# A change to a kernel

A Trainium2 kernel in raw Bass. Each change is traced through the code before it is run; then its result is given, and at the end why.

## The inputs

From the reference program:

~~~python
D_MODEL = 1024
BATCH = 1
SEQ = 256
DEPTH = 2
GRID_W = 64
CTX_LEN = 256
Q_BLOCK = 128
EPS = 1e-6
ROPE_BASE = 10000.0
N_MOD = 6
SC_WIDTH = D_MODEL // 2
SC_IN = 3 * SC_WIDTH
SC_KERNEL = 3
MLA_V = 128
MLA_NOPE = 128
MLA_ROPE = 64
MLA_HEADS = (D_MODEL - SC_WIDTH) // MLA_V
MLA_Q_RANK = 3 * D_MODEL // 8
MLA_KV_RANK = D_MODEL // 4
EVEN_IN = SC_IN + MLA_Q_RANK + MLA_KV_RANK + MLA_ROPE
MLA_SCALE = (MLA_NOPE + MLA_ROPE) ** -0.5
DIFF_WIDTH = 3 * D_MODEL // 4
DIFF_HEAD = 64
DIFF_HEADS = DIFF_WIDTH // (2 * DIFF_HEAD)
DIFF_SCALE = DIFF_HEAD ** -0.5
FNET_WIDTH = D_MODEL - DIFF_WIDTH
FNET_GROUPS = 4
FNET_GROUP_DIM = FNET_WIDTH // FNET_GROUPS
ODD_IN = 3 * DIFF_WIDTH + FNET_WIDTH
D_FF = ((8 * D_MODEL // 3 + 127) // 128) * 128
N_EXPERTS = 8
TOP_K = 2
kernel_name = 'hybrid_diffusion_conv_mla_diffattn_fnet_moe'
_drawn_inputs = setup_inputs
def setup_inputs(seed: int = 0) -> dict:
    key = jax.random.key(seed)
    ks = iter(list(jax.random.split(key, 32)))
    ne, no = (DEPTH + 1) // 2, DEPTH // 2
    D, F, E = D_MODEL, D_FF, N_EXPERTS
    def nrm(shape, std):
        return std * jax.random.normal(next(ks), shape, jnp.float32)
    def gain(shape):
        return 1.0 + nrm(shape, 0.02)
    return {
        'x': nrm((BATCH, SEQ, D), 1.0),
        'c': nrm((BATCH, D), 1.0),
        'ctx': nrm((BATCH, CTX_LEN, D), 1.0),
        'c_ctx': nrm((D,), 1.0),
        'ev_mod_w': nrm((ne, D, N_MOD * D), 0.5 * D ** -0.5),
        'ev_mod_b': nrm((ne, N_MOD * D), 0.02),
        'ev_norm_g': gain((ne, 4, D)),
        'ev_w_in': nrm((ne, D, EVEN_IN), D ** -0.5),
        'ev_conv_w': nrm((ne, SC_KERNEL, SC_WIDTH), SC_KERNEL ** -0.5),
        'ev_q_norm_g': gain((ne, MLA_Q_RANK)),
        'ev_w_uq': nrm((ne, MLA_Q_RANK, MLA_HEADS * (MLA_NOPE + MLA_ROPE)), MLA_Q_RANK ** -0.5),
        'ev_kv_norm_g': gain((ne, MLA_KV_RANK)),
        'ev_w_ukv': nrm((ne, MLA_KV_RANK, MLA_HEADS * (MLA_NOPE + MLA_V)), MLA_KV_RANK ** -0.5),
        'ev_w_out': nrm((ne, D, D), D ** -0.5),
        'ev_ffn_gate': nrm((ne, D, F), D ** -0.5),
        'ev_ffn_up': nrm((ne, D, F), D ** -0.5),
        'ev_ffn_down': nrm((ne, F, D), F ** -0.5),
        'od_mod_w': nrm((no, D, N_MOD * D), 0.5 * D ** -0.5),
        'od_mod_b': nrm((no, N_MOD * D), 0.02),
        'od_norm_g': gain((no, 4, D)),
        'od_w_in': nrm((no, D, ODD_IN), D ** -0.5),
        'od_lambda': nrm((no, 4, DIFF_HEAD), 0.1),
        'od_subln_g': gain((no, 2 * DIFF_HEAD)),
        'od_w_out': nrm((no, D, D), D ** -0.5),
        'od_router': nrm((no, D, E), D ** -0.5),
        'od_exp_gate': nrm((no, E, D, F), D ** -0.5),
        'od_exp_up': nrm((no, E, D, F), D ** -0.5),
        'od_exp_down': nrm((no, E, F, D), F ** -0.5),
    }
def setup_inputs(seed=0):
    import zlib
    import numpy as np
    out = dict(_drawn_inputs(seed))
    spreads = {}
    factors = {'ev_q_norm_g': 4.879, 'ev_kv_norm_g': 7.227, 'od_subln_g': 4.159}
    for name, (base, spread) in spreads.items():
        noise = np.random.default_rng([zlib.crc32(name.encode()), seed]).standard_normal(out[name].shape)
        drawn = base * np.exp(spread * noise) if base else spread * noise
        out[name] = __import__('jax').numpy.asarray(drawn.astype(out[name].dtype))
    for name, factor in factors.items():
        out[name] = (out[name] * factor).astype(out[name].dtype)
    return out
~~~

## The kernel

This version passes the check below. Parts that the changes do not touch are left out, as marked.

~~~python
import math
from contextlib import ExitStack
import concourse.bass as bass
import numpy as np
from concourse import mybir
ALU = mybir.AluOpType
ACT = mybir.ActivationFunctionType
AX = mybir.AxisListType
F32 = mybir.dt.float32
F32R = mybir.dt.float32r
I32 = mybir.dt.int32
P = 128
D = 1024
KD = D // P
# ... lines 15 to 18 left out
NE = 8
# ... lines 20 to 40 left out
SLOTS = 11
SPLITS = 3
# ... lines 43 to 67 left out
for _n, _w in (("cond", 16), ("mod_b0", 96), ("mod_b1", 96), ("norm0", 64), ("norm1", 64), ("conv", 12),
               ("qn", QR), ("kvn", KVR), ("subln", 1), ("lam", 4), ("router", 64)):
# ... lines 70 to 142 left out
TURN = {q: (g + 1) % 11 for q, (kind, g, _) in enumerate(ORDER) if kind == "d" and g != 8}
# ... lines 144 to 149 left out
def build(nc, x_d, vec_d, cst_d, rope_d, dft_d, uq_d, ukv_d, w_d, out_d):
# ... lines 151 to 153 left out
    with ExitStack() as ctx:
# ... lines 155 to 161 left out
        ps = ctx.enter_context(nc.psum_tensor("ps", [P, 8, 512], F32))
# ... lines 163 to 170 left out
        cst = sb("cst", [P, 5, P])
        ident, ones, tri, iota, rot = (cst[:, i, :] for i in range(5))
# ... lines 173 to 248 left out
        router = vc("router").rearrange("p (k e) -> p k e", k=KD)
        lower = vc("mod_b0", 0, 64).rearrange("p (a b) -> p a b", a=NE)
        router_shift, shift_logits = vc("mod_b0", 64, 72), vc("mod_b0", 72, 80)
# ... lines 252 to 255 left out
        L, ex, picked, rank = eight(16), eight(32), eight(48), eight(64)
        top, neg_top, ex_sum, tok_rinv, gate_first, gate_last = (small[:, at:at + 2] for at in (10, 12, 14, 80, 82, 84))
# ... lines 258 to 265 left out
        def turned(t, a, b):
            bank, first = (2 * t, 0) if a < 4 else (2 * t + 1, 4) if a < 6 else (7 - 3 * t, 6)
            return ps[:, bank, (a - first) * P:(b - first) * P]
# ... lines 269 to 299 left out
        def _(sp):
            sp.dma_start(vec[:, :], vec_d).then_inc(vecs_loaded, 16)
            for p, (kind, i) in enumerate(RING):
                if p == 1:
                    sp.dma_start(cst[:, :, :], cst_d).then_inc(sem("cst_loaded"), 16)
# ... lines 305 to 364 left out
        def _(act):
            chain = [0]
            def link(ins):
                chain[0] += 1
                ins.then_inc(sem("act_chain"), 1)
# ... lines 370 to 441 left out
            for p in range(WIN):
# ... lines 443 to 446 left out
                bank = 2 * (p % 2)
# ... lines 448 to 450 left out
                act.activation(dst[0], ps[:, bank, :], ACT.Copy)
                act.activation(dst[1], ps[:, bank + 1, :], ACT.Copy).then_inc(evac_act, 1)
# ... lines 453 to 470 left out
            def attention(name, units, exp, out, begun=None):
                s_ = lambda k: sem(f"{name}_{k}")
                for i in range(len(units) + 3):
# ... lines 474 to 480 left out
                    if 2 <= i <= len(units) + 1:
# ... lines 482 to 486 left out
                        pt, bank = (pt_e, 2) if name == "mla" else (pt_o, 4)
                        act.activation(pt[:, u % 2, 0:n], ps[:, bank + u % 2, 0:n], ACT.Copy).then_inc(s_("pt"), 1)
# ... lines 489 to 498 left out
            def out_e(u):
                h, j, _, _ = units[u]
# ... lines 501 to 596 left out
            def project(p):
                act.wait_ge(w_used, M_OIN + p + 1)
                bank = evac_banks(("i", p))[0]
                if p == OIN_F:
                    act.activation(f_o[:, :, :], ps[:, bank:bank + 2, 0:TL], ACT.Copy).then_inc(evac_act, 1)
                elif p >= OIN_V:
                    c = (p - OIN_V) * 256
                    act.activation(v_o[:, :, c:c + 256],
                                   ps[:, bank:bank + 2, :].rearrange("p b (t n) -> p (b t) n", t=2),
                                   ACT.Copy).then_inc(evac_act, 1)
                elif p >= OIN_K:
                    j = 2 * (p - OIN_K)
                    act.activation(k_o[:, j:j + 2, :], ps[:, bank:bank + 2, :], ACT.Copy).then_inc(evac_act, 1)
                else:
                    act.activation(q_o[:, 2 * p:2 * p + 2, :], ps[:, bank:bank + 2, 0:TL], ACT.Copy, scale=-DIFF_SCALE).then_inc(evac_act, 1)
# ... lines 612 to 659 left out
            def exp_o(i):
                for m in range(2):
                    ins = act.activation(pr_o[:, i % 2, m, :], ps[:, 2 * ((i + 1) % 2) + m, :], ACT.Exp,
                                         bias=small[:, 16 + 2 * i + m:17 + 2 * i + m], scale=-1.0,
                                         accum_out=small[:, 40 + 2 * i + m:41 + 2 * i + m])
                return ins
            def out_o(u):
                h, j, _, _ = ounits[u]
# ... lines 668 to 697 left out
            for p in range(4):
# ... lines 699 to 703 left out
                bank = evac_banks(("t", p))[0]
                squares(N_OY, lambda k: ps[:, bank + k % 2, 0:TL], chunks=(2 * p, 2 * p + 1))
                for k in (2 * p, 2 * p + 1):
                    ins = act.activation(y_o[:, k, :], ps[:, bank + k % 2, 0:TL], ACT.Copy, scale=scl[:, 1, 1, k, 0:1])
                ins.then_inc(evac_act, 1)
# ... lines 709 to 716 left out
            act.activation(tok_rinv, tok_sum, ACT.Ln, bias=eps[:, 0:1], scale=1.0 / D).then_inc(sem("tok_ln"), 1)
            act.wait_ge(sem("tok_ln"), 1)
            act.activation(tok_rinv, tok_rinv, ACT.Exp, scale=-0.5).then_inc(sem("tok_root"), 1)
            act.wait_ge(sem("tok_root"), 1)
            for t, h in tok_parts:
                for a, b in ss_parts[h:2 * h + 1]:
                    ins = act.activation(plain_part(t, a, b), by_pairs(turned(t, a, b)), ACT.Copy, scale=tok_rinv[:, t:t + 1])
                ins.then_inc(sem("tok_f32"), 1)
            act.wait_ge(sem("top_ready"), 1)
            for t in range(2):
                act.activation(ex[:, t, :], L[:, t, :], ACT.Exp, bias=neg_top[:, t:t + 1]).then_inc(sem("ex_ready"), 1)
# ... lines 728 to 747 left out
            def experts(no):
                at = Pass(no)
                def split_next(e, j):
                    J = at.J + j
# ... lines 752 to 823 left out
        def _(dve):
            chain = [0]
            def link(ins):
                chain[0] += 1
                ins.then_inc(sem("dve_chain"), 1)
                dve.wait_ge(sem("dve_chain"), chain[0])
            done = [0]
            def split(upto):
                while done[0] <= min(upto, MAIN - 1):
                    s = done[0]
                    for h in range(2):
                        dve.wait_ge(w_hi, 2 * s + h + 1)
                        ins = dve.tensor_tensor(wl[:, s % SPLITS, half(h)], slot(ring_slot("main", s))[:, half(h)],
                                                wh[:, s % SPLITS, half(h)].bitcast(F32), ALU.subtract)
                    ins.then_inc(w_lo, 1)
# ... lines 839 to 842 left out
            def counted(n, k, ins):
                assert T_AT[n, k] == turned[0]
                turned[0] += 1
                ins.then_inc(t_ready, 1)
# ... lines 847 to 941 left out
            for p in range(WIN + 1):
# ... lines 943 to 955 left out
                bank = 2 * (p % 2)
                dve.tensor_copy(tmp[p % 2], ps[:, bank, :]).then_inc(sem("c_copied"), 1)
                dve.wait_ge(sem("c_copied"), p - 1)
                dve.tensor_tensor(cu[:, p - 2, :, 1:257], ps[:, bank + 1, :].rearrange("p (s t) -> p s t", s=2),
# ... lines 960 to 976 left out
            def rotate(dst, turned, w, signal, buf, heads):
                t = tmp[buf][0:w, 0:heads * TL].rearrange("p (h t) -> p h t", h=heads)
                for h in range(heads):
                    dve.tensor_tensor(t[:, h, :], turned[:, h, :], sinb[0:w, :], ALU.mult)
                    ins = dve.tensor_tensor(dst[:, h, :], dst[:, h, :], cosb[0:w, :], ALU.mult)
                link(ins)
# ... lines 983 to 990 left out
            def attention(name, units, scale, scaled, out, begun=None):
                s_ = lambda k: sem(f"{name}_{k}")
# ... lines 993 to 1022 left out
            def out_e(u):
                h, j, _, _ = units[u]
# ... lines 1025 to 1074 left out
            link(dve.tensor_tensor(weighed, router, mod1[:, 24:24 + KD, 0:1].broadcast_to([P, KD, NE]), ALU.mult))
# ... lines 1076 to 1103 left out
                    if k is not None:
                        if k >= 2:
                            dve.wait_ge(res_done, RES_BEFORE[n] + k - 1)
                        normed(n, y2_e[:, k, cols], tmp[k % 2][:, cols], k)
                    before = (k if k is not None else chunks[-1] + 1) - 1
                    if before in chunks:
                        residual_add(n, 0, 3, before, tmp[before % 2][:, cols])
            inverse(N_EFL)
            sub_residual(N_EFL, range(KD))
            inverse(N_EFC)
            sub_residual(N_EFC, range(2))
            modulate(N_O1L)
            sub_residual(N_EFC, range(2, 4))
            split(M_OIN + 2)
            sub_residual(N_EFC, range(4, KD))
            dve.wait_ge(res_done, 4 * KD)
            dve.memset(small[:, 9:10], 0.0).then_inc(sem("y2_used"), 1)
            split(M_OIN + 3)
            def beside(k):
                if k == 4:
                    split(M_OIN + 4)
            modulate(N_O1C, beside)
            dve.wait_ge(sem("mod_cols"), N_MOD // JOINT)
            take_modulation(1, GAP_MODS - MOD_LAYER0, N_MOD - MOD_LAYER0)
            link(scale_pre(1, 2, 32))
            link(dve.tensor_tensor(router, router, scl[:, 1, 2, :, 0:1].broadcast_to([P, KD, NE]), ALU.mult))
            scale_post(1, 3, 40).then_inc(sem("last_scales"), 1)
            for p in range(OIN_F, OIN):
                split(M_OIN + p + 2)
                if p == 5:
                    dve.wait_ge(sem("shift_logits"), 1)
                    dve.tensor_copy(shift_logits, ps[:, 6, 0:NE]).then_inc(sem("shift_taken"), 1)
                t = p - OIN_F
                if t < 6:
                    dve.wait_ge(sem("orope_ps"), t + 1)
                    dst = q_o[:, 2 * t:2 * t + 2, :] if t < 3 else k_o[:, 2 * t - 6:2 * t - 4, 0:TL]
                    rotate(dst, ps[:, 4 + (t + 1) % 2, :].rearrange("p (h t) -> p h t", h=2), P, sem("orope_done"), t % 2, 2)
            def four_low():
                dve.wait_ge(sem("four_hi"), 1)
                dve.tensor_tensor(al[:, 6:8, 0:TL], ps[:, 6, :].rearrange("p (a b) -> p a b", a=2),
                                  ah[:, 6:8, 0:TL].bitcast(F32), ALU.subtract).then_inc(sem("four_lo"), 1)
            ounits = diff_units()
            def scaled_o(i):
                at = 40 + 2 * i
                first, second = (pr_o[:, i % 2, m, :] for m in range(2))
                link(dve.tensor_scalar(second, second, small[:, at + 1:at + 2], small[:, 7:8], ALU.mult, ALU.mult))
                return dve.scalar_tensor_tensor(out=first, in0=first, scalar=small[:, at:at + 1], in1=second, op0=ALU.mult, op1=ALU.add)
            attention("diff", ounits, 1.0, scaled_o, lambda u: None, four_low)
            for h in range(DH + 1):
                if h % 2 == 0 and h < DH:
                    dve.wait_ge(sem("oroot"), h // 2 + 1)
                if h < DH:
                    dve.scalar_tensor_tensor(out=o_o[:, h, :], in0=o_o[:, h, :], scalar=small[:, 8:9],
                                             in1=o_rinv[:, h, :], op0=ALU.mult, op1=ALU.mult).then_inc(sem("o_ready"), 1)
                if h:
                    dve.wait_ge(sem("o_hi"), h)
                    dve.tensor_tensor(al[:, h - 1, 0:TL], o_o[:, h - 1, :], ah[:, h - 1, 0:TL].bitcast(F32), ALU.subtract
                                      ).then_inc(sem("o_lo"), 1)
            split(M_OOUT + 3)
            def first_split(j):
                for h in range(2):
                    dve.wait_ge(w_hi, 2 * (MAIN + j) + h + 1)
                    ins = dve.tensor_tensor(wl[:, j, half(h)], slot(j)[:, half(h)], wh[:, j, half(h)].bitcast(F32), ALU.subtract)
                ins.then_inc(w_lo, 1)
            first_split(0)
            first_split(1)
            dve.wait_ge(evac_act, evacs(("t", 3), "act"))
            inverse(N_OY)
            pair = lambda v: v.rearrange("p (a b) -> p a b", a=2)
            for p in range(KD // 2):
                if p >= 2:
                    dve.wait_ge(res_done, RES_BEFORE[N_OY] + p - 1)
                two = slice(2 * p, 2 * p + 2)
                counted(N_OY, p, dve.tensor_tensor(pair(tmp[p % 2]), y_o[:, two, :], rinv[:, None, 0:TL].broadcast_to([P, 2, TL]), ALU.mult))
                dve.wait_ge(t_ready, T_AT[N_OY, p] + 1)
                dve.tensor_tensor(x[:, two, 0:TL], x[:, two, 0:TL], pair(tmp[p % 2]), ALU.add).then_inc(res_done, 1)
            dve.wait_ge(sem("tok_squared"), 2 * len(ss_parts))
            dve.tensor_reduce(tok_sum, tok_ss, AX.X, ALU.add).then_inc(sem("tok_summed"), 1)
# ... lines 1182 to 1188 stand in the diff
            dve.tensor_scalar(neg_top, top, -1.0, None, ALU.mult).then_inc(sem("top_ready"), 1)
            pairs = [P, 2, NE, NE]
            other, own = L[:, :, None, :].broadcast_to(pairs), L[:, :, :, None].broadcast_to(pairs)
            ahead, equal = (t2[:, at:at + 128].rearrange("p (t a b) -> p t a b", t=2, a=NE) for at in (0, 128))
            dve.tensor_tensor(ahead, other, own, ALU.is_gt)
            link(dve.tensor_tensor(equal, other, own, ALU.is_equal))
            link(dve.tensor_tensor(equal, equal, lower[:, None, :, :].broadcast_to(pairs), ALU.mult))
            link(dve.tensor_tensor(ahead, ahead, equal, ALU.add))
            link(dve.tensor_reduce(rank, ahead, AX.X, ALU.add))
            dve.tensor_scalar(picked, rank, 1.5, None, ALU.is_lt).then_inc(sem("mask_ready"), 1)
            dve.wait_ge(sem("rank_ps"), 1)
            link(dve.scalar_tensor_tensor(out=flat(rank), in0=ps[:, 6, 16:32], scalar=1.0, in1=flat(picked), op0=ALU.add, op1=ALU.mult))
            for t in range(2):
                ins = dve.tensor_scalar(sel[:, t, :], iota, rank[:, t, 0:1], -1.0, ALU.subtract, ALU.is_equal)
            ins.then_inc(sem("sel_ready"), 1)
            dve.wait_ge(sem("rank_ps"), 2)
            dve.tensor_reduce(cnt[:, :], ps[:, 5, 32:40], AX.X, ALU.max).then_inc(sem("count_ready"), 1)
            tok_rows = lambda t: tok[:, t, :].rearrange("p (a n) -> p a n", a=4)
            def scaled_tokens():
                dve.wait_ge(sem("rows_spread"), 16 * 2)
                for t in range(2):
                    dve.wait_ge(sem("tok_f32"), 3 + t)
                    dve.tensor_tensor(tok_rows(t), plain_tok[t], scale_rows, ALU.mult).then_inc(sem("tok_scaled"), 1)
            def shifted_tokens():
                for t in range(2):
                    dve.wait_ge(sem("tok_scaled"), t + 1)
                    dve.tensor_tensor(tok_rows(t), tok_rows(t), shift_rows, ALU.add).then_inc(sem("tok_shifted"), 1)
            def places():
                dve.wait_ge(sem("ex_ready"), 2)
                by_expert = [P, 2, NE]
                link(dve.tensor_tensor(ex, ex, picked, ALU.mult))
                link(dve.tensor_reduce(ex_sum, ex, AX.X, ALU.add))
                link(dve.reciprocal(ex_sum, ex_sum))
                link(dve.tensor_tensor(ex, ex, ex_sum[:, :, None].broadcast_to(by_expert), ALU.mult))
                link(dve.scalar_tensor_tensor(out=L, in0=iota[:, None, 0:NE].broadcast_to(by_expert), scalar=float(SLOTS_OF), in1=picked,
                                              op0=ALU.mult, op1=ALU.mult))
                link(dve.tensor_tensor(L, L, rank, ALU.add))
                dve.tensor_reduce(row_max, L, AX.X, ALU.max)
                link(dve.tensor_reduce(row_sum, L, AX.X, ALU.add))
                dve.tensor_scalar(rows_of[:, 2:4], row_max, -1.0, None, ALU.add)
                dve.scalar_tensor_tensor(out=rows_of[:, 0:2], in0=row_sum, scalar=-1.0, in1=row_max, op0=ALU.add, op1=ALU.subtract
                                         ).then_inc(sem("rows_ready"), 1)
                for t in range(2):
                    ins = dve.tensor_scalar(back_sel[:, t, :], iota, rank[:, t, NE - 1:NE], -1.0, ALU.subtract, ALU.is_equal)
                link(ins)
                for t in range(2):
                    ins = dve.tensor_scalar(back_sel[:, t, :], back_sel[:, t, :], ex[:, t, NE - 1:NE], None, ALU.mult)
                ins.then_inc(sem("back_sel"), 1)
                link(dve.tensor_tensor(L, L, row_max[:, :, None].broadcast_to(by_expert), ALU.is_equal))
                link(dve.tensor_tensor(L, L, ex, ALU.mult))
                link(dve.tensor_reduce(gate_last, L, AX.X, ALU.add))
                link(dve.tensor_tensor(ex, ex, L, ALU.subtract))
                dve.memset(half_ss, 0.0).then_inc(sem("y_ready"), 1)
                dve.tensor_reduce(gate_first, ex, AX.X, ALU.add).then_inc(sem("gates_ready"), 1)
            dve.wait_ge(sem("count_ready"), 1)
            most = dve.value_load(cnt[0:1, 0:1], min_val=0, max_val=TL)
            summed_rows = [0]
            def sum_rows(count):
                dve.wait_ge(sem("gates_ready"), 1)
                dve.wait_ge(sem("rows_back"), 16 * 4 * count)
                for t in range(2):
                    dve.tensor_scalar(first_row[:, t, :], first_row[:, t, :], gate_first[:, t:t + 1], None, ALU.mult
                                      ).then_inc(sem("rows_summed"), 1)
                for t in range(2):
                    dve.wait_ge(sem("rows_summed"), summed_rows[0] + t + 1)
                    dve.scalar_tensor_tensor(out=last_row[:, t, :], in0=last_row[:, t, :], scalar=gate_last[:, t:t + 1],
                                             in1=first_row[:, t, :], op0=ALU.mult, op1=ALU.add).then_inc(sem("rows_summed"), 1)
                summed_rows[0] += 4
            def first_gathered():
                for h in range(2):
                    dve.wait_ge(sem("first_xe_h"), h + 1)
                    remainder(xe_first, h).then_inc(sem("first_xe_l"), 1)
            def remainder(v, h):
                part = slice(4 * h, 4 * h + 4)
                return dve.tensor_tensor(flat(xel[:, part, :]), v[h], flat(xeh[:, part, :]).bitcast(F32), ALU.subtract)
            def gathered(count):
                dve.wait_ge(sem("xe_h"), count)
                dve.tensor_tensor(flat(xel[:, :, :]), ps[:, 6:8, :].rearrange("p a b -> p (a b)"), flat(xeh[:, :, :]).bitcast(F32),
                                  ALU.subtract).then_inc(sem("xe_l"), 1)
            def experts(no):
                at = Pass(no)
                def split_next(e, j):
                    J = at.J + j
                    for h in range(2):
                        dve.wait_ge(w_hi, 2 * PER_EXPERT * e + (2 * (MAIN + J) + h + 1))
                        ins = dve.tensor_tensor(wl[:, J % SPLITS, piece_half(h)], slot(J % SLOTS)[:, piece_half(h)],
                                                wh[:, J % SPLITS, piece_half(h)].bitcast(F32), ALU.subtract)
                    ins.then_inc(w_lo, 1)
# ... lines 1277 to 1352 left out
        def _(pool):
# ... lines 1354 to 1359 left out
            for n in range(2 * NE):
                pool.dma_start(sent[n * P:(n + 1) * P, :], zeros).then_inc(sem("rows_cleared"), 16)
                pool.dma_start(back[n * P:(n + 1) * P, :], zeros).then_inc(sem("rows_cleared"), 16)
            pool.wait_ge(sem("last_scales"), 1)
            pool.wait_ge(w_used, M_OIN + OIN)
            for n, columns in enumerate((scl[:, 1, 2, :, 0], mod1[:, 24:24 + KD, 0])):
                pool.dma_start(flat_rows[n].rearrange("(k p) -> p k", p=P), columns, allow_slow_non_contiguous=True).then_inc(sem("rows_flat"), 16)
            pool.wait_ge(sem("rows_flat"), 16 * 2)
            for n, dst in enumerate((scale_rows, shift_rows)):
                pool.dma_start(dst, flat_rows[n:n + 1, :].rearrange("o (a n) -> o a n", a=4).broadcast_to([P, 4, TL])).then_inc(sem("rows_spread"), 16)
            pool.wait_ge(sem("rows_spread"), 16 * 2)
            rows = lambda c: bass.IndirectOffsetOnAxis(ap=rows_of[:, c:c + 1], axis=0)
            pool.wait_ge(sem("rows_ready"), 1)
            pool.wait_ge(sem("tok_shifted"), 2)
            pool.wait_ge(sem("rows_cleared"), 16 * 4 * NE)
            for c in range(SENT):
                pool.indirect_dma_start(sent[:, :], rows(c), tok[:, c % 2, :], None).then_inc(sem("rows_moved"), 16)
            pool.wait_ge(sem("rows_moved"), 16 * SENT)
            pool.wait_ge(sem("first_ps"), 2)
            def keep(e, at):
                pool.wait_ge(sem("y_ready"), e + (at.done + 2))
                pool.dma_start(back[bass.ds(SLOTS_OF * e + P * at.no, P), :].rearrange("s (a f) -> s a f", a=4), y
                               ).then_inc(sem("rows_moved"), 16)
            def experts(no):
                at = Pass(no)
                def fetch(e, after):
                    if after is not None:
                        pool.wait_ge(sem("xe_ps"), after)
                    pool.dma_start(came, sent[bass.ds(SLOTS_OF * e + P * no, P), :].rearrange("s (a f) -> s a f", a=4)
                                   ).then_inc(sem("came"), 16)
                if no:
                    fetch(0, at.done - 1)
                fetch(1, at.done if no else None)
                with pool.Fori(0, NE - 2) as e:
                    keep(e, at)
                    fetch(e + 2, e + (at.done + 1))
                keep(NE - 2, at)
            def fetch_rows():
                for c in range(4):
                    pool.indirect_dma_start((first_row, last_row)[c // 2][:, c % 2, :], None, back[:, :], rows(c)
                                            ).then_inc(sem("rows_back"), 16)
            pool.wait_ge(sem("count_ready"), 1)
            most = pool.value_load(cnt[0:1, 0:1], min_val=0, max_val=TL)
            experts(0)
            pool.wait_ge(sem("rows_moved"), 16 * (SENT + NE - 1))
            pool.wait_ge(w_lo, MAIN + PIECES - SLOTS + 2)
            fetch_rows()
            with pool.If(most > P):
                pool.wait_ge(sem("y_rest"), 1)
                keep(NE - 1, Pass(0))
                pool.wait_ge(sem("rows_moved"), 16 * (SENT + NE))
                experts(1)
                pool.wait_ge(sem("y_rest"), 2)
                keep(NE - 1, Pass(1))
                pool.wait_ge(sem("rows_moved"), 16 * (SENT + 2 * NE))
                pool.wait_ge(sem("rows_back"), 16 * 4)
                fetch_rows()
        @block.tensor
        def _(pe):
            def mm3(out, lh, ll, rh, rl, start, stop):
                pe.matmul(out, lh, rh, start=start, stop=False)
                pe.matmul(out, lh, rl, start=False, stop=False)
                return pe.matmul(out, ll, rh, start=False, stop=stop)
            summed = [0]
            def sum_square(n, k, parts=1, first=None, last=None):
                j = SQ_AT[n, k]
                assert j == summed[0]
                summed[0] += 1
                count = {N_Q: QR, N_KV: KVR, N_EYL: 4, N_EYC: 4}.get(n, KD)
                cols = cols_of(n)
                W = cols.stop - cols.start
                if k == 0 and sums_free(n):
                    pe.wait_ge(root_ready, sums_free(n))
                pe.wait_ge(sq_ready, j + 1)
                for i in range(parts):
                    mm = pe.matmul(ps[:, bank_of(n), 0:W], ones, sq[:, j % 2, i * W:(i + 1) * W], start=(k == 0 and i == 0),
                                   stop=(k == count - 1 and i == parts - 1))
                mm.then_inc(ssq_done, 1)
# ... lines 1438 to 1443 stand in the diff
                    if p:
                        sum_squares(n, (2 * p - 2, 2 * p - 1))
                sum_squares(n, (6, 7))
            def mod_piece(n):
                q, j = divmod(n, JOINT)
                pe.wait_ge(*ring_landed("mod", n))
                if j == 0 and q >= 2:
                    pe.wait_ge(sem("mod_rows"), q - 1)
                w = slot(ring_slot("mod", n))
                for k in range(KD):
                    at = 32 * (k % 4)
                    mm = pe.matmul(ps[at:at + 32, 6 + q % 2, 0:256], cond_columns(k, j), w[:, k * 256:(k + 1) * 256],
                                   start=(j == 0 and k < 4), stop=(j == JOINT - 1 and k >= 4))
                mm.then_inc(mod_used, 1)
            def mod_cols(q):
                pe.wait_ge(sem("mod_rows"), q + 1)
                at = 256 + 48 * (JOINT * q // MOD_LAYER0) + 4 * JOINT * (q % (MOD_LAYER0 // JOINT) // 2)
                out = ps[:, 6 + q % 2, at:at + 4 * JOINT].rearrange("p (j c s) -> p j c s", c=2, s=2)
                for c in range(2):
                    mm = pe.matmul(out[:, :, c, :], mod_row(q)[:, c * P:(c + 1) * P], pick_rows, start=True, stop=True)
                mm.then_inc(sem("mod_cols"), 1)
            def claim(e):
                older = [max([v for v in EVACS[:EVAC_AT[e]] if b in evac_banks(v)], key=EVAC_AT.get, default=None)
                         for b in evac_banks(e)]
                for who, taken in (("act", evac_act), ("dve", evac_dve)):
                    counts = [evacs(v, who) for v in older if v and evac_by(v) == who]
                    if counts:
                        pe.wait_ge(taken, max(counts))
            def half_piece(s, bank, h, ready=None, between={}):
                b = s % SPLITS
                cols = slice(h * TL, (h + 1) * TL)
                order = [(c, k) for k in range(KD) for c in range(2)] if ready else [(c, k) for c in range(2) for k in range(KD)]
                for n, (c, k) in enumerate(order):
                    if ready and c == 0:
                        ready(k)
                    at = k * 256 + c * P
                    opens, closes = (n == 0, n == 2 * KD - 1) if ready else (k == 0, k == KD - 1)
                    mm = mm3(ps[:, bank, c * TL:(c + 1) * TL], wh[:, b, at:at + P], wl[:, b, at:at + P],
                             ah[:, k, cols], al[:, k, cols], opens, closes)
                    if (c, k) in between:
                        between[c, k]()
                    if n == 2 * KD - 1:
                        mm.then_inc(w_used if h else sem("half_used"), 1)
            def piece(s, W, first=None, widths=(P, P), tokens=False, half_way=None):
                pe.wait_ge(w_lo, s + 1)
                claim(main_evac(s))
                bank = evac_banks(main_evac(s))[0]
                b = s % SPLITS
                if tokens:
                    for t in range(4):
                        if t == 2 and half_way:
                            half_way()
                        for k in range(KD):
                            mm = mm3(ps[:, bank + t // 2, (t % 2) * 256:(t % 2) * 256 + 256],
                                     ah[:, k, t * P:(t + 1) * P], al[:, k, t * P:(t + 1) * P],
                                     wh[:, b, k * 256:(k + 1) * 256], wl[:, b, k * 256:(k + 1) * 256],
                                     k == 0, k == KD - 1)
                else:
                    order = [(c, k) for k in range(KD) for c in range(2)] if first else [(c, k) for c in range(2) for k in range(KD)]
                    for c, k in order:
                        if first and c == 0:
                            first(k)
                        at = k * 256 + c * P
                        mm = mm3(ps[:, bank + c, 0:W], wh[:, b, at:at + P], wl[:, b, at:at + P],
                                 ah[:, k, 0:W], al[:, k, 0:W], k == 0, k == KD - 1)
                mm.then_inc(w_used, 1)
            pe.wait_ge(cond_ready, 1)
            mod_piece(0)
            mod_piece(1)
            pe.wait_ge(sem("cst_loaded"), 16)
            pe.wait_ge(sem("lam_prod"), 1)
            pe.matmul(ps[:, 5, 0:2], ones[0:64, :], small[0:64, 0:2], start=True, stop=True).then_inc(sem("lam_sums"), 1)
            pe.wait_ge(sem("pick_ready"), 1)
            def filler(n):
                mod_piece(n)
                if n % JOINT == 1 and n > JOINT:
                    mod_cols(n // JOINT - 1)
            filler(2)
            for n in range(3, MOD_FIRST):
# ... lines 1523 to 1563 left out
            def attention(name, units, scores, pv, pr, filler, begun=0, ahead=0, paired=False):
                s_ = lambda k: sem(f"{name}_{k}")
# ... lines 1566 to 1677 left out
            sum_squares(N_EFC, range(2, KD))
            sum_squares(N_O1L)
            mod_piece(GAP_MODS + 1)
            mod_piece(GAP_MODS + 2)
            pe.wait_ge(sem("y2_dve"), 4)
            def turn(t):
                src = q_o[:, 2 * t:2 * t + 2, :] if t < 3 else k_o[:, 2 * t - 6:2 * t - 4, 0:TL]
                pe.wait_ge(evac_act, evacs(("i", t if t < 3 else t - 3 + OIN_K), "act"))
                if t >= 2:
                    pe.wait_ge(sem("orope_done"), t - 1)
                else:
                    pe.wait_ge(root_ready, ROOT_AT[N_O1C] + 1)
                pe.matmul(ps[:, 4 + (t + 1) % 2, :], rot, src, start=True, stop=True).then_inc(sem("orope_ps"), 1)
            def latent_chunk(k):
                pe.wait_ge(mod_lo, MOD_BEFORE[N_O1L] + k + 1)
                if k in (2, 5):
                    filler(GAP_MODS + 2 + (k + 1) // 3)
            def context_sum(k):
                if 2 <= k < 6:
                    sum_square(N_O1C, k + 2)
            def context_chunk(k):
                pe.wait_ge(mod_lo, MOD_BEFORE[N_O1C] + k + 1)
            ounits = diff_units()
            def scores_o(i):
                h, j, n, _ = ounits[i]
                for m in range(2):
                    mm = pe.matmul(ps[:, 2 * ((i + 1) % 2) + m, :], q_o[64 * m:64 * m + 64, h, j * P:(j + 1) * P],
                                   k_o[64 * m:64 * m + 64, h, :], start=True, stop=True)
                return mm
            def first_scores():
                pe.wait_ge(evac_act, evacs(("i", 8), "act"))
                pe.wait_ge(sem("orope_done"), 4)
                scores_o(0).then_inc(sem("diff_scores"), 1)
            for p in range(OIN):
                piece(M_OIN + p, T if OIN_K <= p < OIN_V else TL, {0: latent_chunk, 2: context_sum, OIN_K: context_chunk}.get(p), tokens=p >= OIN_V,
                      half_way=first_scores if p == OIN - 1 else None)
                if p == 1:
                    sum_squares(N_O1C, range(4))
                if p < 3:
                    filler(GAP_MODS + 5 + p)
                if p == 3:
                    mod_cols(11)
                if OIN_F <= p < OIN_F + 6:
                    turn(p - OIN_F)
                if p == 4:
                    pe.wait_ge(sem("router_shift"), 1)
                    pe.wait_ge(sem("last_scales"), 1)
                    pe.matmul(ps[:, 6, 0:NE], ones, router_shift, start=True, stop=True).then_inc(sem("shift_logits"), 1)
                if p == 7:
                    pe.wait_ge(sem("dftc_loaded"), 16)
                    pe.wait_ge(sem("dftt_loaded"), 16)
                    pe.wait_ge(evac_act, evacs(("i", OIN_F), "act"))
                    pe.wait_ge(sem("shift_taken"), 1)
                    for t in range(2):
                        for c in range(2):
                            mm = pe.matmul(ps[:, 6 + t, c * 256:(c + 1) * 256], f_o[:, c, t * P:(t + 1) * P], dftc, start=True, stop=True)
                    mm.then_inc(sem("four_ps"), 1)
            pe.wait_ge(sem("four_mid"), 1)
            for c in range(2):
                for n in range(4):
                    t, part = n // 2, n % 2
                    mm = pe.matmul(ps[:, 6, c * TL:(c + 1) * TL], mid[:, 2 * t + c, part * P:(part + 1) * P],
                                   dftt[:, 2 * t + part, :], start=(n == 0), stop=(n == 3))
            mm.then_inc(sem("four_ps"), 1)
            pe.wait_ge(evac_act, evacs(("i", OIN - 1), "act"))
            pe.wait_ge(sem("orope_done"), 6)
            def head_sums(n):
                pe.wait_ge(sem("osq_ready"), n + 1)
                pe.matmul(ps[:, HEAD_SUMS[n], :], ones, o_sq[:, 2 * n:2 * n + 2, :], start=True, stop=True).then_inc(sem("ossq_done"), 1)
            def early_norms(i):
                if i == 2:
                    pe.wait_ge(sem("four_lo"), 1)
                if i == len(ounits) + 1:
                    pe.wait_ge(sem("diff_exp"), len(ounits))
                    for n in range(DH // 2 - 1):
                        head_sums(n)
            attention("diff", ounits, scores_o, lambda u, b: v_o[:, b, ounits[u][0] * P:(ounits[u][0] + 1) * P],
                      lambda u, b: pr_o[:, u % 2, 0, b * P:(b + 1) * P], early_norms, 1, 1)
            pe.wait_ge(sem("diff_out"), len(ounits))
# ... lines 1757 to 1762 stand in the diff
                for t in range(2):
                    mm = pe.transpose(turned(t, k, k + 1), x[:, k, t * P:(t + 1) * P], ident)
# ... lines 1765 to 1772 stand in the diff
            pe.matmul(ps[:, 6, 24:32], ones, both[:, 0:8], start=False, stop=True).then_inc(sem("rank_ps"), 1)
            pe.matmul(ps[:, 5, 32:40], ones, both[:, 0:8], start=True, stop=False)
            pe.matmul(ps[:, 5, 32:40], ones, both[:, 8:16], start=False, stop=True).then_inc(sem("rank_ps"), 1)
            def first_gather():
                pe.wait_ge(sem("sel_ready"), 1)
                for h in range(2):
                    for k in range(4 * h, 4 * h + 4):
                        for t in range(2):
                            if k == 4 * h:
                                pe.wait_ge(sem("tok_f32"), 2 * h + t + 1)
                            mm = pe.matmul(ps[:, 6 + h, (k % 4) * P:(k % 4 + 1) * P], plain_tok[t][:, k // 2, (k % 2) * P:(k % 2 + 1) * P], sel[:, t, :],
                                           start=(t == 0), stop=(t == 1))
                    mm.then_inc(sem("first_ps"), 1)
            def gather(count):
                pe.wait_ge(sem("came"), 16 * count)
                for k in range(KD):
                    mm = pe.transpose(ps[:, 6 + k // 4, (k % 4) * P:(k % 4 + 1) * P], came[:, k // 2, (k % 2) * P:(k % 2 + 1) * P], ident)
                mm.then_inc(sem("xe_ps"), 1)
            first_gather()
            pe.wait_ge(sem("count_ready"), 1)
            most = pe.value_load(cnt[0:1, 0:1], min_val=0, max_val=TL)
            def experts(no):
                at = Pass(no)
                def gate_up(J, g, half, e):
                    b = J % SPLITS
                    pe.wait_ge(w_lo, PER_EXPERT * e + (MAIN + J + 1))
                    for k in range(4):
                        kk = 4 * half + k
                        mm = mm3(ps[:, g % 2, :], xeh[:, kk, :], xel[:, kk, :], wh[:, b, k * 512:(k + 1) * 512],
                                 wl[:, b, k * 512:(k + 1) * 512], kk == 0, kk == KD - 1)
                    mm.then_inc(w_used, 1)
                def down(J, g, e, halves=False):
                    b = J % SPLITS
                    pe.wait_ge(w_lo, PER_EXPERT * e + (MAIN + J + 1))
                    pe.wait_ge(sem("hT_lo"), 11 * e + (at.turned + g + 1))
                    order = [(f, c) for c in range(2) for f in range(2)] if halves else [(f, c) for f in range(2) for c in range(2)]
                    for f, c in order:
                        w0 = f * D + c * 512
                        mm = mm3(ps[:, 3 + c, :], sh[:, g % 2, f * P:(f + 1) * P], sl[:, g % 2, f * P:(f + 1) * P],
                                 wh[:, b, w0:w0 + 512], wl[:, b, w0:w0 + 512], g == 0 and f == 0, g == 10 and f == 1)
                        if halves and (f, c) == (1, 0):
                            mm.then_inc(sem("y_half"), 1)
                    mm.then_inc(w_used, 1)
                def turn_hidden(g, count):
                    pe.wait_ge(sem("moe_hid"), count)
                    for b in range(2):
                        mm = pe.transpose(ps[:, 5, b * P:(b + 1) * P], hh(g)[:, b * P:(b + 1) * P], ident)
                    mm.then_inc(sem("hid_T"), 1)
                def body(e, order, turn):
                    for q, (kind, g, half) in enumerate(order):
                        J = at.J + 2 + q
                        if (kind, g, half) == ("gu", 0, 0):
                            pe.wait_ge(sem("xe_h"), e + (at.done + 1))
                            pe.wait_ge(sem("xe_l"), e + (at.done + 1))
                        if (kind, g) == ("d", 0):
                            pe.wait_ge(sem("y_ready"), e + (at.done + 1))
                        if kind == "gu":
                            gate_up(J, g, half, e)
                        else:
                            down(J, g, e, order is LAST_ORDER and g == 10)
                        if q == GATHER and order is ORDER:
                            gather(e + (at.done + 1))
                        if q in turn:
                            g = turn[q]
                            if q >= GATHER - 1:
                                pe.wait_ge(sem("hT_lo"), 11 * e + (at.turned + (g or 11)))
                            turn_hidden(g, 11 * e + (at.hid + (g or 11) + 1))
                if no:
                    pe.wait_ge(sem("out_ready"), 16 * no)
                    gather(at.done)
                    pe.wait_ge(sem("xe_h"), at.done)
                    pe.wait_ge(sem("xe_l"), at.done)
                for half in range(2):
                    if not no:
                        pe.wait_ge(sem("first_xe_h"), half + 1)
                        pe.wait_ge(sem("first_xe_l"), half + 1)
                    gate_up(at.J + half, 0, half, 0)
                turn_hidden(0, at.hid + 1)
# ... lines 1851 to 1893 left out
def _constants():
    cst = np.zeros((P, 5, P), np.float32)
    r = np.arange(P)
    cst[r, 0, r] = 1.0
    cst[:, 1, :] = 1.0
    cst[:, 2, :] = r[:, None] < r[None, :]
    cst[:, 3, :] = r[None, :]
    for m in range(P):
        if m % 64 < 32:
            cst[m + 32, 4, m] = -1.0
        else:
            cst[m - 32, 4, m] = 1.0
# ... lines 1906 to 1919 left out
    both = np.stack([np.cos(a), -np.sin(a)]) / norm
    dft[:, 256:] = both.reshape(2, 2, P, TL).transpose(2, 1, 0, 3).reshape(P, 1024)
    return cst, rope, dft
def kernel(x, c, ctx, c_ctx, ev_mod_w, ev_mod_b, ev_norm_g, ev_w_in, ev_conv_w, ev_q_norm_g, ev_w_uq,
# ... lines 1924 to 1939 left out
    cst, rope, dft = _constants()
# ... lines 1941 to 1959 left out
        both = np.stack([gate[e].reshape(D, NF, P), up[e].reshape(D, NF, P)], 2)
        both = both.reshape(2, 4, P, 11, 512).transpose(3, 0, 2, 1, 4).reshape(11, 2, P, PIECE)
# ... lines 1962 to 1972 left out
    arrays = {"x": xT, "vec": vec, "cst": cst, "rope": rope, "dft": dft, "uq": _chunked(A(ev_w_uq)[0]),
# ... lines 1974 to 1981 left out
~~~

## The check

Each version is built for the chip and then run in the instruction-level simulator with its race detector on. The run must end, and the outputs must be finite and agree with the reference within bounds. A version can fail by a data race, a semaphore race, a deadlock, NaN or inf, wrong values, a read of memory that it has not written, or a refusal by the build. The simulator fills memory that was never written with NaN and refuses most reads of bytes that still belong to an earlier tile. The race detector takes semaphore waits and drains, with what follows from them, as order. Queue order serves between TensorE's matmuls and transposes, except in the row-tile case below; on another engine it does not order a compute instruction's write after an earlier compute instruction's read, whatever the distance. It also counts as data races, when nothing orders them, two engines on one PSUM bank and 32-partition quadrant, reads included; two matmuls from different row tiles of one tiling mode into one bank and quadrant; and two Pool instructions in which different Q7 cores both read or both write the same 16 partitions, the cores being counted from each operand's start partition. A wait on an engine's compute instruction covers its earlier compute instructions. Most reads of SBUF or PSUM bytes last written under another tensor's name are refused, padding included.

## Change 1, to the kernel above

~~~diff
--- before.py
+++ after.py
@@ -1182,7 +1182,7 @@
             dve.wait_ge(sem("logits_ps"), 1)
             dve.wait_ge(sem("tok_root"), 1)
             for t in range(2):
-                ins = dve.scalar_tensor_tensor(out=L[:, t, :], in0=ps[:, 5 + t, 0:NE], scalar=tok_rinv[:, t:t + 1], in1=shift_logits,
+                ins = dve.scalar_tensor_tensor(out=L[:, t, :], in0=ps[:, 5, t * NE:(t + 1) * NE], scalar=tok_rinv[:, t:t + 1], in1=shift_logits,
                                                op0=ALU.mult, op1=ALU.add)
             link(ins)
             link(dve.tensor_reduce(top, L, AX.X, ALU.max))
@@ -1438,6 +1438,9 @@
             def sum_squares(n, chunks=range(KD)):
                 for k in chunks:
                     sum_square(n, k)
+            def keep_busy(bank, times):
+                for _ in range(times):
+                    pe.matmul(ps[:, bank, :], ones, cst[:, 0:4, :].rearrange("p a b -> p (a b)"), start=True, stop=True)
             def out_pieces(first, W, n, ready=None):
                 for p in range(4):
                     piece(first + p, W, None if p else ready)
@@ -1757,6 +1760,7 @@
             head_sums(DH // 2 - 1)
             out_pieces(M_OOUT, TL, N_OY, lambda k: pe.wait_ge(sem("o_lo"), min(k + 1, DH)))
             pe.wait_ge(evac_act, evacs(("t", 3), "act"))
+            keep_busy(6, 2)
             for k in range(KD):
                 if k % 2 == 0:
                     pe.wait_ge(res_done, RES_BEFORE[N_OY] + k // 2 + 1)
@@ -1765,8 +1769,9 @@
                 if k + 1 in [b for _, b in ss_parts]:
                     mm.then_inc(sem("tok_ps"), 1)
                 for t in range(2):
-                    mm = pe.matmul(ps[:, 5 + t, 0:NE], x[:, k, t * P:(t + 1) * P], router[:, k, :], start=(k == 0), stop=(k == KD - 1))
+                    mm = pe.matmul(ps[:, 5, t * NE:(t + 1) * NE], x[:, k, t * P:(t + 1) * P], router[:, k, :], start=(k == 0 and t == 0), stop=(k == KD - 1 and t == 1))
             mm.then_inc(sem("logits_ps"), 1)
+            keep_busy(6, 4)
             pe.wait_ge(sem("mask_ready"), 1)
             both = small[:, 48:64]
             pe.matmul(ps[:, 6, 16:32], tri, both, start=True, stop=False)
~~~

### Trace

1. The hunks, in order.
 - DVE: the logit read moves from `ps[:, 5 + t, 0:NE]` to `ps[:, 5, t * NE:(t + 1) * NE]`, giving bank 5 columns 0:8 and 8:16.
 - PE: `keep_busy(bank, times)` is defined. It reads `ones` and `cst[:, 0:4, :]` and writes one whole bank.
 - PE: `keep_busy(6, 2)` comes after the `evac_act` wait and before the `res_done` waits.
 - PE: the logit matmuls go to bank 5 for both t, with start only at k=0, t=0 and stop only at k=7, t=1.
 - PE: `keep_busy(6, 4)` comes between `logits_ps` and the `mask_ready` wait.

2. Operands of `keep_busy`. `cst` is `[P, 5, P]`, so planes 0 to 3 are 512 adjacent fp32 columns, and the output `ps[:, bank, :]` is 512 fp32, exactly one 2 KiB bank. `ones` is 128 by 128. All three use 128 partitions from 0. A moving operand of 512 and an output of one bank are what the Trainium skill's TensorE page permits. The bytes come from the DMA into `cst[:, :, :]`, and the PE waited `cst_loaded` 16 at its start. No printed line writes `cst` later. This closes.

3. Does the shared bank 5 keep both accumulations? At k=0, t=0, start clears the bits of bank 5 in all four quadrants (M=128) and writes columns 0:8. At k=0, t=1, start is false and columns 8:16 have clear bits, so they are overwritten and their bits set. At k=1 to 7 both halves add. The Trainium skill's PSUM page gives this as a working idiom for groups on disjoint columns. `half_piece` uses the same shape: `opens` true only at n=0 while both c halves share a bank.

4. Does anything clear bank 5 between those matmuls? The transposes between them go to `turned(t, k, k + 1)`. For t=0: bank 0 for k 0–3, bank 1 for k 4–5, bank 7 for k 6–7. For t=1: banks 2, 3 and 4. None is 5, so the bits survive to k=7. `logits_ps` is incremented by k=7, t=1, and matmuls complete in program order, so it covers the t=0 group also.

5. DVE side. It waits `logits_ps` 1 and then reads columns 0:8 with `tok_rinv[:, 0:1]` and 8:16 with `tok_rinv[:, 1:2]`. These match the writer's t. The dtype and shape stay `[P, 8]` fp32, with one PSUM tensor input. Values are unchanged.

6. Can PE touch bank 5 while DVE reads it? After the logits the PE writes bank 6 in `keep_busy(6, 4)`, then waits `mask_ready`. DVE signals that after `link(ins)` and the whole ranking, so both logit reads are finished before `ps[:, 5, 32:40]` is written with start.

7. Can DVE or ACT touch bank 6 during `keep_busy(6, 4)`? Had t=1 logits stayed there, DVE would collide with it. They moved, and the next DVE read of bank 6 is `ps[:, 6, 16:32]` after `rank_ps` 1. ACT reads `turned` banks 0–4 and 7. Clean.

8. Do the filler's values leak into the rank sums? The filler sets every bit of bank 6. Then `ps[:, 6, 16:32]` with `start=True` clears the bank and overwrites 16:32, and 24:32 accumulates on that. Filler data survives only in columns nobody reads before `first_gather`, whose t=0 matmuls carry start. It never reaches a result.

9. `keep_busy(6, 2)` runs before `res_done` is waited, whereas the old bank 6 write came after. Who could still read bank 6?
 - `four_lo` was waited at i=2 of the attention.
 - The attention's outputs are covered by `diff_out` at `len(ounits)`.
 - Head sums: `o_lo` up to DH implies DVE passed all `oroot` waits.
 - Output pieces: `evac_act` through ("t", 3) covers ACT's copies and the squares before them.
 - The `N_OY` square sums sit in `bank_of(N_OY)`, and ACT's root reads that bank perhaps after this wait.

10. Is `bank_of(N_OY)` 6? Its definition is left out. Other evidence: mod pieces hold banks 6 and 7 through layer 0 while square sums run, and `turn` to banks 5 and 4 waits `ROOT_AT[N_O1C] + 1`, which points to sums in 4 or 5. That favours a free bank 6 but does not prove it for `N_OY`. No collision is shown by printed lines.

11. Waits: no increment is added or removed; `logits_ps` still gets one. `keep_busy` waits on nothing, so no cycle arises. PE writes to bank 6 are ordered by the queue, all being full-array tiles.

12. Weighing: flags, columns and bank 5 reads are consistent, and bank 6 is free of readers in the second filler. The riskiest access is the first filler beside the root of `N_OY`; the `evac_act` wait closes the copies, and only the unseen `bank_of` leaves a possible PSUM race. The forecast is a pass, with a bank conflict as the remaining danger.

Verdict before the run: it passes the check (chance of passing: 83 in 100).

### Result

The version passed the check. It also gave the right result on a Trainium2 chip.

## Why change 1 passed

A near version failed with a data race:

~~~text
PsumBankConflict: PSUM bank conflict (core 0): DVE READ(ps) and the earlier PE WRITE(ps) both use PSUM bank 6, partitions 0-31, and nothing orders them: the earlier instruction is PE instruction #4198 and engine DVE is only synchronized with PE instructions through #4194.
Prior Instruction I-10685 :  PE Matmult out=[dt.float32@ps_set+3072:[[4096, 128], [1, 512]]] in=[dt.float32@cst_set:[[640, 128], [1, 512]], dt.float32@cst_set+128:[[640, 128], [1, 128]]] start_tensor_calc=True stop_tensor_calc=True tile_size=(128, 128) tile_position=(0, 0) 
[cut]
~~~

From that version to this one:

~~~diff
--- before.py
+++ after.py
@@ -1183,5 +1183,5 @@
             dve.wait_ge(sem("tok_root"), 1)
             for t in range(2):
-                ins = dve.scalar_tensor_tensor(out=L[:, t, :], in0=ps[:, 5 + t, 0:NE], scalar=tok_rinv[:, t:t + 1], in1=shift_logits,
+                ins = dve.scalar_tensor_tensor(out=L[:, t, :], in0=ps[:, 5, t * NE:(t + 1) * NE], scalar=tok_rinv[:, t:t + 1], in1=shift_logits,
                                                op0=ALU.mult, op1=ALU.add)
             link(ins)
@@ -1770,5 +1770,5 @@
                     mm.then_inc(sem("tok_ps"), 1)
                 for t in range(2):
-                    mm = pe.matmul(ps[:, 5 + t, 0:NE], x[:, k, t * P:(t + 1) * P], router[:, k, :], start=(k == 0), stop=(k == KD - 1))
+                    mm = pe.matmul(ps[:, 5, t * NE:(t + 1) * NE], x[:, k, t * P:(t + 1) * P], router[:, k, :], start=(k == 0 and t == 0), stop=(k == KD - 1 and t == 1))
             mm.then_inc(sem("logits_ps"), 1)
             keep_busy(6, 4)
~~~

The weakest place is the second filler, `keep_busy(6, 4)`. It writes bank 6 on the PE right after the `logits_ps` increment, with no wait, while DVE, released by that increment, reads the logits.

In the near version DVE read `ps[:, 5 + t, 0:NE]`, so t=1 came from bank 6. The message fits: DVE was synchronized through PE #4194, and the filler's four matmuls reach #4198, a 512-column write with `ones` and `cst`.

Here both logit groups sit in bank 5, columns 0:8 and 8:16. The next PE write to bank 5 follows `mask_ready`, and DVE's next read of bank 6 follows `rank_ps`. The kernel before change 1 also read bank 6, but had no filler: its next PE write there waited for `mask_ready`.

Sharing a bank needs the new flags. The single start at k=0, t=0 clears the bank's bits; t=1 then overwrites its own columns, and the later matmuls add. No transpose in the loop goes to bank 5. The deciding rules are the PSUM page's: two engines on one bank and quadrant must be ordered, and groups with disjoint columns may share one `first_mm`. The message confirms the first.

The trace in hindsight. The forecast was right. Step 7 decided it: had the t=1 logits stayed in bank 6, "DVE would collide with it", exactly the near version's fault. Steps 3 and 4 close the accumulation.

Step 3 overstates its parallel: in `half_piece`, `opens` is true only at n=0 when `ready` is given; otherwise it is `k == 0` for each c half, and the halves run one after the other. The argument for bank 5 does not need that parallel.

Step 11 is false in "all being full-array tiles": `mod_piece` writes `ps[at:at + 32, 6 + q % 2, 0:256]`, 32 partitions each. Those writes come earlier and change nothing here.

Step 10 rested on the left-out `bank_of(N_OY)` and a guess from other waits. The pass settles that doubt for the checker: the first filler meets no unordered reader of bank 6. The chip run gave the right result.

To carry over. When filler matmuls are added after a semaphore increment, check every bank that the released engine still reads against the filler's bank. If interleaved accumulations are moved into one shared bank and quadrant to avoid it, check that only the first matmul there carries start.
